# A change to a kernel

A Trainium2 kernel in Tile for eight cores. Each change is traced through the code before it is run; then its result is given, and at the end why.

## The inputs

From the reference program:

~~~python
D_MODEL = 1024
BATCH = 1
SEQ = 2048
DEPTH = 1
GRID_W = 64
CTX_LEN = 256
POOL_GROUPS = 4
POOL_GROUP_DIM = 128
POOL_WIDTH = POOL_GROUPS * POOL_GROUP_DIM
POOL_WINDOWS = (2, 4, 8, 16)
DIFF_HEADS = 4
DIFF_HEAD_DIM = 64
DIFF_WIDTH = DIFF_HEADS * 2 * DIFF_HEAD_DIM
GQA_HEADS = 8
GQA_KV_HEADS = 2
GQA_HEAD_DIM = 64
GQA_GROUP = GQA_HEADS // GQA_KV_HEADS
GQA_WIDTH = GQA_HEADS * GQA_HEAD_DIM
GQA_KV_WIDTH = GQA_KV_HEADS * GQA_HEAD_DIM
N_BRANCHES = 3
BRANCH_WIDTH = 512
IN_SPLITS = (POOL_WIDTH, POOL_WIDTH, DIFF_WIDTH, DIFF_WIDTH, DIFF_WIDTH, DIFF_WIDTH,
             GQA_WIDTH, GQA_KV_WIDTH, GQA_KV_WIDTH, GQA_WIDTH, N_BRANCHES * D_MODEL)
IN_WIDTH = 2 * POOL_WIDTH + 4 * DIFF_WIDTH + 2 * GQA_WIDTH + 2 * GQA_KV_WIDTH + N_BRANCHES * D_MODEL
ROPE_AXIS_DIM = 32
ROPE_BASE = 10000.0
Q_BLOCK = 128
NORM_EPS = 1e-6
kernel_name = "hybrid_pool_diffattn_gqa_diffusion_block"
_first_inputs = setup_float32
_narrow_inputs = setup_float32
~~~

The reference program's inputs, by name, type and shape, before any split over the cores:

~~~text
x: bfloat16 [1, 2048, 1024]
c: bfloat16 [1, 1024]
ctx: bfloat16 [1, 256, 1024]
c_ctx: bfloat16 [1024]
ada_w: bfloat16 [1, 1024, 3072]
ada_b: bfloat16 [1, 3072]
norm_g: bfloat16 [1, 1024]
w_in: bfloat16 [1, 1024, 7424]
pool_w: bfloat16 [1, 4, 128, 128]
pool_scale: bfloat16 [1, 512]
diff_q_norm: bfloat16 [1, 64]
diff_k_norm: bfloat16 [1, 64]
diff_lambda: bfloat16 [1, 4, 64]
diff_subln: bfloat16 [1, 128]
gqa_q_norm: bfloat16 [1, 64]
gqa_k_norm: bfloat16 [1, 64]
w_branch: bfloat16 [1, 3, 512, 1024]
w_out: bfloat16 [1, 1024, 1024]
~~~

## The kernel

This version passes the check below.

~~~python
import numpy as np
import concourse.bass as bass
from concourse import mybir
from concourse.kernels.custom_comms.operand import get_peer_info
from concourse.libnrt import PhysicalAddress
from concourse.replica_groups import logical_to_physical_core_id
F32 = mybir.dt.float32
BF = mybir.dt.bfloat16
FH = mybir.dt.float16
I32 = mybir.dt.int32
AF = mybir.ActivationFunctionType
OP = mybir.AluOpType
X = mybir.AxisListType.X
GROUPS = [list(range(8))]
EPS = 1e-6
ALL = ("core_a", "core_b", "hbm")
WINDOWS = (2, 4, 8, 16)
VW = 2 * 66 + 4 * 130
V1 = 132
def input_shard_spec():
    return {
        "ctx": (None, ALL, None),
        "ada_w": (None, None, ALL),
        "ada_b": (None, ALL),
    }
def _tables():
    t = np.arange(2048)
    inv = np.power(10000.0, -np.arange(0, 32, 2, dtype=np.float32) / 32.0).astype(np.float32)
    ar = (t // 64).astype(np.float32)[:, None] * inv[None]
    ac = (t % 64).astype(np.float32)[:, None] * inv[None]
    cos = np.concatenate([np.cos(ar), np.cos(ar), np.cos(ac), np.cos(ac)], 1)
    sin = np.concatenate([-np.sin(ar), np.sin(ar), -np.sin(ac), np.sin(ac)], 1)
    rope = np.stack([cos, sin], 1)
    rope = rope.reshape(8, 2, 128, 2, 64).transpose(0, 2, 1, 3, 4)
    cnt = np.zeros((4, 2048), np.float32)
    for g, w in enumerate(WINDOWS):
        left = w // 2
        right = w - 1 - left
        cnt[g] = np.minimum(t + right + 1, 2048) - np.maximum(t - left, 0)
    inv_cnt = (1.0 / cnt).reshape(4, 8, 256).transpose(1, 0, 2)
    mask = np.ones((8, 16), np.float32)
    mask[0, :8] = 0
    mask[7, 8:] = 0
    return (np.ascontiguousarray(rope.reshape(8, 128, 256), np.float32),
            np.ascontiguousarray(inv_cnt.reshape(8, 1, 1024), np.float32),
            np.ascontiguousarray(mask.reshape(8, 1, 16), np.float32))
def _route(arm, src, dst):
    base = arm.logical - arm.logical % 8
    a, b = (PhysicalAddress.from_phys(logical_to_physical_core_id(base + r, 0), node_id=0) for r in (src, dst))
    return get_peer_info(a, b)
def kernel(tc, ins, outs):
    nc = tc.nc
    V, A, G, PE, SY = nc.vector, nc.scalar, nc.gpsimd, nc.tensor, nc.sync
    out = outs[0]
    x, ctx, ada_w, ada_b = ins["x"], ins["ctx"], ins["ada_w"], ins["ada_b"]
    w_in = ins["w_in"][0].rearrange("(k p) n -> p k n", p=128)
    w_branch, w_out = ins["w_branch"], ins["w_out"]
    rope_np, cnt_np, mask_np = _tables()
    rope_d = nc.inline_tensor(rope_np, name="rope_tab")
    cnt_d = nc.inline_tensor(cnt_np, name="cnt_tab")
    mask_d = nc.inline_tensor(mask_np, name="mask_tab")
    id_d = nc.inline_tensor(np.eye(128, dtype=np.float16), name="ident_tab")
    recv = [[nc.dram_tensor(f"recv_rows{q}{h}", [7, 128, 512], BF) for h in range(2)] for q in range(2)]
    from contextlib import ExitStack
    with ExitStack() as es:
        const = es.enter_context(tc.tile_pool(name="const", bufs=1))
        sm = es.enter_context(tc.tile_pool(name="sm", bufs=4))
        wp = es.enter_context(tc.tile_pool(name="wp", bufs=6))
        pB = es.enter_context(tc.tile_pool(name="pB", bufs=3, space=bass.MemoryType.PSUM))
        pA = es.enter_context(tc.tile_pool(name="pA", bufs=1, space=bass.MemoryType.PSUM))
        es.enter_context(tc.manual_schedule(engines={mybir.EngineType.PE}))
        ee = es.enter_context(ExitStack())
        early = ee.enter_context(tc.tile_pool(name="early", bufs=1))
        wk = ee.enter_context(tc.tile_pool(name="wk", bufs=2))
        def two(name="two"):
            return pB.tile([128, 2, 512], F32, name=name, tag="s")
        def bank(name="bank", shape=(128, 512), dt=F32):
            return pB.tile(list(shape), dt, name=name, tag="s")
        cc = const.tile([128, 2, 8], BF, name="cc")
        SY.dma_start(out=cc[:, 0, :], in_=ins["c"][0].rearrange("(p k) -> p k", p=128))
        SY.dma_start(out=cc[:, 1, :], in_=ins["c_ctx"][:].rearrange("(p k) -> p k", p=128))
        aw = wp.tile([128, 8, 384], BF, name="aw", tag="wc")
        SY.dma_start(out=aw[:], in_=ada_w[0].rearrange("(p k) n -> p k n", p=128))
        ab = const.tile([1, 384], BF, name="ab")
        SY.dma_start(out=ab[:], in_=ada_b[:, :])
        xs = early.tile([48, 1024], BF, name="xs")
        SY.dma_start(out=xs[16:48, :], in_=ctx[0])
        pid = nc.sync.partition_id()
        x0 = [const.tile([128, 1024], BF, name=f"x0_{t}") for t in range(2)]
        for t in range(2):
            SY.dma_start(out=x0[t][:], in_=x[0, bass.ds(pid * 256 + t * 128, 128), :])
        SY.dma_start(out=xs[0:8, :], in_=x[0, bass.ds((pid * 256 + 2040) % 2048, 8), :])
        SY.dma_start(out=xs[8:16, :], in_=x[0, bass.ds((pid * 256 + 256) % 2048, 8), :])
        ident = const.tile([128, 128], FH, name="ident")
        SY.dma_start(out=ident[:], in_=id_d[:, :])
        RW = 1664 + 512
        rows = early.tile([1, RW], BF, name="rows")
        G.dma_start(out=rows[:, 0:1024], in_=ins["norm_g"][:, :])
        for i, nm in enumerate(("diff_k_norm", "gqa_k_norm", "diff_q_norm", "gqa_q_norm")):
            G.dma_start(out=rows[:, 1664 + 64 * i:1728 + 64 * i], in_=ins[nm][0:1, :])
        G.dma_start(out=rows[:, 1024:1536], in_=ins["pool_scale"][:, :])
        G.dma_start(out=rows[:, 1536:1664], in_=ins["diff_subln"][:, :])
        G.dma_start(out=rows[:, 1920:2176], in_=ins["diff_lambda"][0:1].rearrange("o a d -> o (a d)"))
        def wchunk(c0, n, after=None):
            if n == 512:
                w = wp.tile([128, 8, 512], BF, name="wc", tag="wc")
            else:
                w = early.tile([128, 8, n], BF, name="wn")
            if after is not None:
                V.tensor_copy(w[:, 0, 0:1], after)
            SY.dma_start(out=w[:, :, 0:n], in_=w_in[:, :, c0:c0 + n])
            return w
        ones = const.tile([128, 128], FH, name="ones")
        V.memset(ones[:], 1.0)
        onesb = const.tile([128, 128], BF, name="onesb")
        G.memset(onesb[:], 1.0)
        identb = const.tile([128, 128], BF, name="identb")
        G.tensor_copy(identb[:], ident[:])
        hls = [const.tile([128, 128], BF, name=f"hl{i}") for i in range(3)]
        for h_ in hls:
            G.memset(h_[:], 0.0)
        v_mine = const.tile([128, 2, VW], BF, name="v_mine")
        vc_mine = const.tile([32, VW], BF, name="vc_mine")
        G.memset(v_mine[:], 1.0)
        G.memset(vc_mine[:], 1.0)
        def rsqrt(ms, shape, tag):
            y = sm.tile(shape, F32, name="rs_y", tag=tag + "y")
            a = sm.tile(shape, F32, name="rs_a", tag=tag + "a")
            V.tensor_single_scalar(a[:].bitcast(I32), ms.bitcast(I32), 1, op=OP.logical_shift_right)
            V.tensor_scalar(out=y[:].bitcast(I32), in0=a[:].bitcast(I32), scalar1=-1.0, scalar2=float(0x5F3759DF), op0=OP.mult, op1=OP.add)
            for _ in range(2):
                V.tensor_mul(out=a[:], in0=y[:], in1=y[:])
                V.scalar_tensor_tensor(out=a[:], in0=a[:], scalar=-0.5, in1=ms, op0=OP.mult, op1=OP.mult)
                V.scalar_tensor_tensor(out=y[:], in0=a[:], scalar=1.5, in1=y[:], op0=OP.add, op1=OP.mult)
            return y
        th = sm.tile([128, 2, 8], F32, name="c_th")
        A.activation(th[:], cc[:], AF.Tanh, scale=0.5)
        V.tensor_scalar(out=th[:], in0=th[:], scalar1=1.0, scalar2=0.5, op0=OP.add, op1=OP.mult)
        cact = const.tile([128, 8, 2], FH, name="cact")
        V.tensor_mul(out=cact[:].rearrange("p k v -> p v k"), in0=th[:], in1=cc[:])
        adap = bank("adap")
        for j in range(3):
            for k in range(8):
                PE.matmul(adap[:, 2 * j:2 * j + 2], lhsT=aw[:, k, j * 128:(j + 1) * 128], rhs=cact[:, k, :], start=(k == 0), stop=False)
            PE.matmul(adap[:, 2 * j:2 * j + 2], lhsT=ab[0:1, j * 128:(j + 1) * 128], rhs=ones[0:1, 0:2], start=False, stop=True)
        ada_mine = const.tile([128, 6], F32, name="ada_mine")
        V.tensor_copy(ada_mine[:], adap[:, 0:6])
        ada = const.tile([128, 8, 6], F32, name="ada")
        w_dk = wchunk(1536, 512, after=ada_mine[:, 0:1])
        w_gkv = wchunk(3584, 256)
        rope = early.tile([128, 2, 2, 64], F32, name="rope")
        SY.dma_start(out=rope[:], in_=rope_d[bass.ds(pid, 1), :, :].rearrange("o p (t s d) -> (o p) t s d", t=2, s=2))
        w_dv = wchunk(2048, 512)
        w_dq = wchunk(1024, 512)
        w_gq = wchunk(3072, 512)
        hmask = const.tile([128, 16], F32, name="hmask")
        SY.dma_start(out=hmask[:], in_=mask_d[bass.ds(pid, 1), 0, :].to_broadcast([128, 16]))
        with tc.collective(replica_groups=GROUPS, shared_outs=[ada[:]], sems=1) as cc1:
            inc = cc1.remote_dma_broadcast_einops(ada[:], ada_mine[:], remote_sem=cc1.sems[0], repeat="R p f -> S p R f")
            cc1.wait_inc(cc1.sems[0], inc, acquire=[ada[:]])
        mod = ada[:].rearrange("p r (j v) -> p (r j) v", v=2)
        ss = const.tile([128, 3], F32, name="ss")
        G.memset(ss[:], 1.0)
        xr = ((x0[0], 128), (x0[1], 128), (xs, 48))
        for i, (t_, P) in enumerate(xr):
            sq = wk.tile([128, 1024], BF, name="sq", tag="sq")
            if i == 1:
                V.scalar_tensor_tensor(out=sq[:P], in0=t_[:], scalar=1.0, in1=t_[:], op0=OP.mult, op1=OP.mult, accum_out=ss[:P, i:i + 1])
            else:
                A.activation(sq[:P], t_[:], AF.Square, accum_out=ss[:P, i:i + 1])
        ms = sm.tile([128, 3], F32, name="ms")
        V.tensor_scalar(out=ms[:], in0=ss[:], scalar1=1.0 / 1024, scalar2=EPS, op0=OP.mult, op1=OP.add)
        rs = rsqrt(ms[:], [128, 3], "x")
        xn = []
        for i, (t_, P) in enumerate(xr):
            n_ = early.tile([P, 1024], FH, name=f"xn{i}")
            V.tensor_scalar_mul(out=n_[:], in0=t_[:], scalar1=rs[:P, i:i + 1])
            xn.append(n_)
        colp = bank("colp")
        for k in range(13):
            PE.matmul(colp[:, k:k + 1], lhsT=rows[0:1, k * 128:(k + 1) * 128], rhs=ones[0:1, 0:1], start=True, stop=True)
        cols = const.tile([128, 13], F32, name="cols")
        V.tensor_copy(cols[:], colp[:, 0:13])
        brp = bank("brp")
        PE.matmul(brp[:], lhsT=ones[0:1, :], rhs=rows[0:1, 1664:2176], start=True, stop=True)
        gf = early.tile([128, 4, 64], F32, name="gf")
        dl = const.tile([128, 4, 64], F32, name="dl")
        A.copy(gf[:, 0:2, :], brp[:, 0:128].rearrange("p (a d) -> p a d", d=64))
        A.activation(gf[:, 2:4, :], brp[:, 128:256].rearrange("p (a d) -> p a d", d=64), AF.Copy, scale=0.125)
        A.copy(dl[:], brp[:, 256:512].rearrange("p (a d) -> p a d", d=64))
        ra = early.tile([128, 4, 2, 64], FH, name="ra")
        rb = early.tile([128, 4, 2, 64], FH, name="rb")
        gs = early.tile([128, 4, 64], F32, name="gs")
        gv4 = gf[:].rearrange("p n (b s i) -> p (n b) s i", s=2, i=16)
        gs4 = gs[:].rearrange("p n (b s i) -> p (n b) s i", s=2, i=16)
        for s in range(2):
            G.tensor_copy(gs4[:, :, s, :], gv4[:, :, 1 - s, :])
        for n in range(4):
            G.tensor_tensor(out=ra[:, n], in0=rope[:, :, 0, :], in1=gf[:, None, n, :].to_broadcast([128, 2, 64]), op=OP.mult)
            G.tensor_tensor(out=rb[:, n], in0=rope[:, :, 1, :], in1=gs[:, None, n, :].to_broadcast([128, 2, 64]), op=OP.mult)
        sc1 = const.tile([128, 2, 8], F32, name="sc1")
        for v in range(2):
            V.scalar_tensor_tensor(out=sc1[:, v, :], in0=mod[:, 8:16, v], scalar=1.0, in1=cols[:, 0:8], op0=OP.add, op1=OP.mult)
        hT = const.tile([128, 8, 304], FH, name="hT")
        for k2 in range(4):
            hp = pB.tile([128, 2, 512], FH, name="hp", tag="s")
            for j in range(2):
                ks = slice((2 * k2 + j) * 128, (2 * k2 + j + 1) * 128)
                PE.transpose(hp[:, j, 0:128], xn[0][:, ks], ident[:])
                PE.transpose(hp[:, j, 128:256], xn[1][:, ks], ident[:])
                PE.transpose(hp[:, j, 256:304], xn[2][:, ks], ident[0:48, 0:48])
            for j in range(2):
                k = 2 * k2 + j
                if j:
                    A.activation(hT[:, k, 0:272], hp[:, j, 0:272], AF.Identity, scale=sc1[:, 0, k:k + 1], bias=mod[:, k, 0:1])
                else:
                    V.tensor_scalar(out=hT[:, k, 0:272], in0=hp[:, j, 0:272], scalar1=sc1[:, 0, k:k + 1], scalar2=mod[:, k, 0:1], op0=OP.mult, op1=OP.add)
                V.tensor_scalar(out=hT[:, k, 272:304], in0=hp[:, j, 272:304], scalar1=sc1[:, 1, k:k + 1], scalar2=mod[:, k, 1:2], op0=OP.mult, op1=OP.add)
        def proj(dst, P, lo, w, n, c0=0):
            for k in range(8):
                PE.matmul(dst, lhsT=hT[:, k, lo:lo + P], rhs=w[:, k, c0:c0 + n], start=(k == 0), stop=(k == 7))
        def rotate(src, P, heads, t, tag):
            nh = sum(n for n, _ in heads)
            raw = wk.tile([128, 640], FH, name="raw", tag="raw")
            sq = wk.tile([128, 640], F32, name="hsq", tag="hsq")
            w = nh * 64
            A.copy(raw[:P, 0:w], src)
            A.activation(sq[:P, 0:w], src, AF.Square)
            r = wk.tile([128, 640], FH, name="rot", tag=tag)
            t2 = wk.tile([128, 640], FH, name="ht2", tag="ht2")
            h0 = 0
            for n, kind in heads:
                a = raw[:P, h0 * 64:(h0 + n) * 64]
                d = r[:P, h0 * 64:(h0 + n) * 64]
                b = t2[:P, h0 * 64:(h0 + n) * 64]
                a3, d3 = (z.rearrange("p (h d) -> p h d", d=64) for z in (a, d))
                if t is None:
                    V.tensor_mul(out=d3, in0=a3, in1=gf[:P, None, kind, :].to_broadcast([P, n, 64]))
                else:
                    V.tensor_mul(out=d3, in0=a3, in1=ra[:P, None, kind, t, :].to_broadcast([P, n, 64]))
                    a5, b5 = (z.rearrange("p (h b s i) -> p h b s i", b=2, s=2, i=16) for z in (a, b))
                    r5 = rb[:P, kind, t, :].rearrange("p (b s i) -> p b s i", s=2, i=16)
                    for s in range(2):
                        G.tensor_tensor(out=b5[:, :, :, s, :], in0=a5[:, :, :, 1 - s, :], in1=r5[:, None, :, s, :].to_broadcast([P, n, 2, 16]), op=OP.mult)
                h0 += n
            return sq, r, t2
        def sums(sq, P, nh, dst):
            V.reduce_sum(dst, sq[:P, 0:nh * 64].rearrange("p (h d) -> p h d", d=64), axis=X)
        kT_mine = const.tile([128, 5, 288], FH, name="kT_mine")
        hk = const.tile([128, 3, 10], F32, name="hk")
        G.memset(hk[:], 1.0)
        krows = ((272, 32, None, 256), (0, 128, 0, 0), (128, 128, 1, 128))
        kr = []
        for i, (lo, P, t, col) in enumerate(krows):
            p = two("kp")
            proj(p[:P, 0, :], P, lo, w_dk, 512)
            proj(p[:P, 1, 0:128], P, lo, w_gkv, 128)
            sq, r, t2 = rotate(p[:P].rearrange("p a b -> p (a b)")[:, 0:640], P, ((8, 0), (2, 1)), t, f"rk{i}")
            sums(sq, P, 10, hk[:P, i, :])
            if t is not None:
                V.tensor_add(out=r[:P], in0=r[:P], in1=t2[:P])
            kr.append(r)
        V.tensor_scalar(out=hk[:], in0=hk[:], scalar1=1.0 / 64, scalar2=EPS, op0=OP.mult, op1=OP.add)
        rk = rsqrt(hk[:].rearrange("p a b -> p (a b)"), [128, 30], "k")
        def keys_out():
            kns = []
            for i, (lo, P, t, col) in enumerate(krows):
                kn = wk.tile([128, 640], FH, name="kn", tag="kn")
                V.tensor_mul(out=kn[:P].rearrange("p (h d) -> p h d", d=64), in0=kr[i][:P].rearrange("p (h d) -> p h d", d=64), in1=rk[:P, 10 * i:10 * i + 10, None].to_broadcast([P, 10, 64]))
                kp = bank("kt", (128, 5, 128), FH)
                for b in range(5):
                    PE.transpose(kp[:, b, 0:P], kn[:P, b * 128:(b + 1) * 128], ident[0:P, 0:P])
                A.copy(kT_mine[:, :, col:col + P], kp[:, :, 0:P])
        def values(lo, P, dst):
            p = two("vp")
            proj(p[:P, 0, :], P, lo, w_dv, 512)
            proj(p[:P, 1, 0:128], P, lo, w_gkv, 128, 128)
            A.copy(dst[:, V1:VW].rearrange("p (h d) -> p h d", d=130)[:, :, 0:128], p[:P, 0, :].rearrange("p (h d) -> p h d", d=128))
            A.copy(dst[:, 0:V1].rearrange("p (h d) -> p h d", d=66)[:, :, 0:64], p[:P, 1, 0:128].rearrange("p (h d) -> p h d", d=64))
        values(0, 128, v_mine[:, 0, :])
        values(128, 128, v_mine[:, 1, :])
        values(272, 32, vc_mine[:])
        keys_out()
        kT = const.tile([128, 8, 5, 288], FH, name="kT")
        v_all = const.tile([128, 8, 2, VW], BF, name="v_all")
        vc_all = const.tile([128, 2, VW], BF, name="vc_all")
        with tc.collective(replica_groups=GROUPS, shared_outs=[kT[:], v_all[:], vc_all[:]], sems=3) as c2:
            i0 = c2.remote_dma_broadcast_einops(kT[:].rearrange("p r b t -> p r (b t)"), kT_mine[:].rearrange("p b t -> p (b t)"), remote_sem=c2.sems[0], repeat="R p f -> S p R f")
            i2 = c2.remote_dma_broadcast_einops(v_all[:].rearrange("p r b t -> p r (b t)"), v_mine[:].rearrange("p b t -> p (b t)"), remote_sem=c2.sems[1], repeat="R p f -> S p R f")
            i1 = sum(c2.remote_dma_broadcast_einops(vc_all[:, j, :], vc_mine[16 * j:16 * j + 16, :], remote_sem=c2.sems[2], repeat="R p f -> S (R p) f") for j in range(2))
            c2.wait_inc(c2.sems[0], i0, acquire=[kT[:]])
            c2.wait_inc(c2.sems[1], i2, acquire=[v_all[:]])
            c2.wait_inc(c2.sems[2], i1, acquire=[vc_all[:]])
        kc = const.tile([128, 5, 2, 128], FH, name="kc")
        for b in range(5):
            V.tensor_copy(kc[:, b, :, :].rearrange("p j (r i) -> p j r i", i=16), kT[:, :, b, 256:288].rearrange("p r (j i) -> p j r i", i=16))
        qT = const.tile([128, 8, 256], FH, name="qT")
        hq = const.tile([128, 2, 2, 8], F32, name="hq")
        qr, qns = [], []
        for a, (w, kind) in enumerate(((w_dq, 2), (w_gq, 3))):
            for t in range(2):
                p = two("qp")
                proj(p[:, 0, :], 128, t * 128, w, 512)
                sq, r, t2 = rotate(p[:, 0, :], 128, ((8, kind),), t, f"rk{t}")
                sums(sq, 128, 8, hq[:, a, t, :])
                V.tensor_add(out=r[:, 0:512], in0=r[:, 0:512], in1=t2[:, 0:512])
                qr.append(r)
            hqa = hq[:, a].rearrange("p t h -> p (t h)")
            V.tensor_scalar(out=hqa, in0=hqa, scalar1=1.0 / 64, scalar2=EPS, op0=OP.mult, op1=OP.add)
            rq = rsqrt(hqa, [128, 16], "q")
            for t in range(2):
                qn = early.tile([128, 512], FH, name=f"qn{a}{t}")
                src = qr[2 * a + t][:, 0:512]
                rr = rq[:, 8 * t:8 * t + 8]
                if a == 0:
                    V.tensor_mul(out=qn[:, 0:512].rearrange("p (h d) -> p h d", d=64), in0=src.rearrange("p (h d) -> p h d", d=64), in1=rr[:, :, None].to_broadcast([128, 8, 64]))
                else:
                    for s in range(2):
                        V.tensor_mul(out=qn[:, 0:512].rearrange("p (h s d) -> p s h d", s=2, d=64)[:, s], in0=src.rearrange("p (s h d) -> p s h d", s=2, d=64)[:, s], in1=rr[:, 4 * s:4 * s + 4, None].to_broadcast([128, 4, 64]))
                qns.append((a, t, qn))
        def queries_out():
            for a, t, qn in qns:
                kp = bank("qt", (128, 4, 128), FH)
                for b in range(4):
                    PE.transpose(kp[:, b, :], qn[:, b * 128:(b + 1) * 128], ident[:])
                A.copy(qT[:, 4 * a:4 * a + 4, t * 128:(t + 1) * 128], kp[:])
        sg = const.tile([128, 12, 256], FH, name="sg")
        tg = const.tile([128, 24, 256], FH, name="tg")
        wcache = {}
        def gate_proj(p, w, hf):
            for j in range(2):
                b = 2 * hf + j
                for k in range(8):
                    PE.matmul(p[:, j * 256:(j + 1) * 256], lhsT=w[:, k, b * 128:(b + 1) * 128], rhs=hT[:, k, 0:256], start=(k == 0), stop=(k == 7))
        w_sg = [wchunk(c0, 512) for c0 in (512, 2560, 3840)]
        icnt = const.tile([128, 4, 256], F32, name="icnt")
        pw = const.tile([128, 4, 128], BF, name="pw")
        def silu_gate(br, hf, pool):
            p = bank("gate")
            gate_proj(p, w_sg[br], hf)
            tt = pool.tile([128, 512], FH, name="gth", tag="gth")
            A.activation(tt[:], p[:], AF.Tanh, scale=0.5)
            V.scalar_tensor_tensor(out=sg[:, br * 4 + 2 * hf:br * 4 + 2 * hf + 2, :].rearrange("p b t -> p (b t)"), in0=tt[:], scalar=1.0, in1=p[:], op0=OP.add, op1=OP.mult)
        def merge_gate(c6, hf):
            c0 = 4352 + 512 * c6
            p = bank("mgate")
            gate_proj(p, wcache[c0], hf)
            A.activation(tg[:, c6 * 4 + 2 * hf:c6 * 4 + 2 * hf + 2, :].rearrange("p b t -> p (b t)"), p[:], AF.Tanh, scale=0.5)
        def load_merge(c6):
            c0 = 4352 + 512 * c6
            wcache[c0] = wchunk(c0, 512)
        silu_gate(0, 0, early)
        silu_gate(0, 1, early)
        silu_gate(1, 0, early)
        silu_gate(1, 1, early)
        queries_out()
        ee.close()
        late = es.enter_context(tc.tile_pool(name="late", bufs=1, reuse_waits="tile"))
        wk = es.enter_context(tc.tile_pool(name="wk2", bufs=2, reuse_waits="tile"))
        ptp = es.enter_context(tc.tile_pool(name="ptp", bufs=3, reuse_waits="tile"))
        gb = const.tile([128, 1024], FH, name="gb")
        def gate_row():
            p = two("gb")
            for j in range(8):
                gd = wk.tile([128, 128], FH, name="gd", tag="gd")
                V.tensor_scalar(out=gd[:], in0=ident[:], scalar1=mod[:, 16 + j, 0:1], scalar2=0.5, op0=OP.mult, op1=OP.mult)
                PE.matmul(p[:, j // 4, (j % 4) * 128:(j % 4 + 1) * 128], lhsT=ones[:], rhs=gd[:], start=True, stop=True)
            A.copy(gb[:], p[:].rearrange("p a t -> p (a t)"))
        pscale = const.tile([128, 4], F32, name="pscale")
        G.tensor_scalar(out=pscale[:], in0=cols[:, 8:12], scalar1=0.5, scalar2=1.0, op0=OP.mult, op1=OP.mult)
        subln = const.tile([128, 1], F32, name="subln")
        G.tensor_scalar(out=subln[:], in0=cols[:, 12:13], scalar1=0.8 * 0.5, scalar2=1.0, op0=OP.mult, op1=OP.mult)
        lp = sm.tile([128, 2, 64], F32, name="lp")
        V.tensor_mul(out=lp[:], in0=dl[:, 0::2, :], in1=dl[:, 1::2, :])
        ls = sm.tile([128, 2], F32, name="ls")
        V.reduce_sum(ls[:], lp[:], axis=X)
        A.activation(ls[:], ls[:], AF.Exp)
        nlam = const.tile([128, 1], F32, name="nlam")
        V.scalar_tensor_tensor(out=nlam[:], in0=ls[:, 1:2], scalar=-0.2, in1=ls[:, 0:1], op0=OP.add, op1=OP.subtract)
        G.tensor_tensor(out=hT[:, :, 256:272], in0=hT[:, :, 256:272], in1=hmask[:, None, :].to_broadcast([128, 8, 16]), op=OP.mult)
        bT = [const.tile([128, 4, 256], BF, name=f"bT{i}") for i in range(3)]
        pls = {}
        w_pool = wchunk(0, 512)
        SY.dma_start(out=icnt[:], in_=cnt_d[bass.ds(pid, 1), 0, :].to_broadcast([128, 1024]).rearrange("p (g t) -> p g t", g=4))
        SY.dma_start(out=pw[:], in_=ins["pool_w"][0].rearrange("g c d -> c g d"))
        def pool_u2(g2):
            p = two("u")
            for j in range(2):
                g = 2 * g2 + j
                for k in range(8):
                    PE.matmul(p[:, j, 0:272], lhsT=w_pool[:, k, g * 128:(g + 1) * 128], rhs=hT[:, k, 0:272], start=(k == 0), stop=(k == 7))
            for j in range(2):
                pool_u(2 * g2 + j, p[:, j, :])
        def pool_u(g, p):
            win = WINDOWS[g]
            u = late.tile([128, 272], F32, name=f"u{g}")
            A.copy(u[:, 8:264], p[:, 0:256])
            A.copy(u[:, 0:8], p[:, 256:264])
            A.copy(u[:, 264:272], p[:, 264:272])
            cur, n, s = u, 272, 1
            while s < win:
                nx = wk.tile([128, 272], F32, name="ws", tag=f"ws{s.bit_length() % 2}")
                n -= s
                G.tensor_tensor(out=nx[:, 0:n], in0=cur[:, 0:n], in1=cur[:, s:s + n], op=OP.add)
                cur, s = nx, 2 * s
            st = 8 - win // 2
            a_ = late.tile([128, 256], F32, name="pa", tag="pa")
            G.tensor_tensor(out=a_[:], in0=cur[:, st:st + 256], in1=icnt[:, g, :], op=OP.mult)
            pl = late.tile([128, 256], FH, name=f"pl{g}")
            G.tensor_tensor(out=pl[:], in0=a_[:], in1=u[:, 8:264], op=OP.subtract)
            pls[g] = pl
        def pool_mix():
            p2 = two("mix")
            for g in range(4):
                PE.matmul(p2[:, g // 2, (g % 2) * 256:(g % 2 + 1) * 256], lhsT=pw[:, g, :], rhs=pls[g][:], start=True, stop=True)
            for g in range(4):
                V.scalar_tensor_tensor(out=bT[0][:, g, :], in0=p2[:, g // 2, (g % 2) * 256:(g % 2 + 1) * 256], scalar=pscale[:, g:g + 1], in1=sg[:, g, :], op0=OP.mult, op1=OP.mult)
        ysum = late.tile([128, 2, 8, 128], F32, name="ysum")
        wb = {}
        wo = {}
        def load_wo(hf):
            wo[hf] = wp.tile([128, 8, 512], BF, name="wo", tag="wc")
            SY.dma_start(out=wo[hf][:], in_=w_out[0].rearrange("(k p) n -> p k n", p=128)[:, :, hf * 512:(hf + 1) * 512])
        def load_wb(i):
            wb[i] = wp.tile([128, 4, 1024], BF, name=f"wb{i}", tag="wc")
            SY.dma_start(out=wb[i][:], in_=w_branch[0, i].rearrange("(b p) n -> p b n", p=128))
        def branch(i, qt, dst=None):
            p = two("z")
            for m in range(8):
                for c in range(4):
                    PE.matmul(p[:, m // 4, (m % 4) * 128:(m % 4 + 1) * 128], lhsT=wb[i][:, c, m * 128:(m + 1) * 128], rhs=bT[i][:, c, qt * 128:(qt + 1) * 128], start=(c == 0), stop=(c == 3))
            for mh in range(2):
                t_ = tg[:, i * 8 + mh * 4:i * 8 + mh * 4 + 4, qt * 128:(qt + 1) * 128]
                p3 = p[:, mh, :].rearrange("p (m t) -> p m t", t=128)
                acc = ysum[:, qt, mh * 4:mh * 4 + 4, :]
                if i == 0:
                    V.scalar_tensor_tensor(out=acc, in0=t_, scalar=1.0, in1=p3, op0=OP.add, op1=OP.mult)
                else:
                    z = wk.tile([128, 4, 128], F32, name="z", tag="z")
                    V.scalar_tensor_tensor(out=z[:], in0=t_, scalar=1.0, in1=p3, op0=OP.add, op1=OP.mult)
                    if dst is None:
                        G.tensor_tensor(out=acc, in0=acc, in1=z[:], op=OP.add)
                    else:
                        V.tensor_add(out=dst[:, mh * 4:mh * 4 + 4, :], in0=acc, in1=z[:])
        ys, ress = {}, {}
        def last_branch(qt):
            ys[qt] = late.tile([128, 8, 128], BF, name="y", tag="y")
            branch(2, qt, ys[qt])
        def project_out(qt):
            res = wk.tile([128, 1024], BF, name="res", tag="res")
            p = two("res")
            for hf in range(2):
                for k in range(8):
                    PE.matmul(p[:, hf, :], lhsT=ys[qt][:, k, :], rhs=wo[hf][:, k, :], start=(k == 0), stop=(k == 7))
            out4 = out[0].rearrange("(r q p) (h n) -> q h r p n", q=2, p=128, h=2)[qt]
            for hf in range(2):
                hs = slice(hf * 512, (hf + 1) * 512)
                gy = wk.tile([128, 512], F32, name="gy", tag="z")
                V.tensor_mul(out=gy[:], in0=p[:, hf, :], in1=gb[:, hs])
                V.tensor_add(out=res[:, hs], in0=gy[:], in1=x0[qt][:, hs])
            SY.dma_start(out=out[0, qt * 128:(qt + 1) * 128, :], in_=res[:])
            rq = recv[qt]
            with tc.collective(replica_groups=GROUPS, shared_outs=[rq[0][:], rq[1][:]], sems=2, alternate_barrier_sems=True) as c3:
                for arm in tc.SwitchCoreId([mybir.EngineType.Pool], n=128):
                    rank = arm.logical % 8
                    if rank == 0:
                        total = sum(_route(arm, r, 0).peer_dma_mask.bit_count() for r in range(1, 8))
                        c3.wait_entry_barrier(synchronizes=[rq[0][:], rq[1][:]])
                        for hf in range(2):
                            c3.wait_inc(c3.sems[hf], total, acquire=[rq[hf][:]])
                            G.dma_start(out=out4[hf, 1:8], in_=rq[hf][:])
                    else:
                        to = _route(arm, rank, 0)
                        for hf in range(2):
                            c3.remote_dma(rq[hf][rank - 1], res[:, hf * 512:(hf + 1) * 512], remote_sem=c3.sems[hf], pid=to.peer_pid, routing_id=to.peer_routing_id, dma_engine_mask=to.peer_dma_mask)
        units = [(qt, blk) for qt in range(2) for blk in range(8)]
        mxs, mTs, pts, avs = {}, {}, {}, {}
        ofs, onq = {}, {}
        def key_tile(kt, kb, r):
            if kt < 16:
                return kT[r, kt // 2, kb, (kt % 2) * 128:(kt % 2) * 128 + 128]
            return kc[r, kb, kt - 16, :]
        def S(i):
            u, g = divmod(i, 5)
            qt, blk = units[u]
            kb = min(blk, 4)
            n = 512 if g < 4 else 256
            if g == 0:
                mxs[u] = sm.tile([128, 2, 5], F32, name="mx", tag="mx")
            s = two("sc")
            for m in range(2):
                r = slice(64 * m, 64 * m + 64)
                rhs = kT[r, 2 * g:2 * g + 2, kb, 0:256] if g < 4 else kc[r, kb, :, :]
                PE.matmul(s[:, m, 0:n], lhsT=qT[r, blk, qt * 128:(qt + 1) * 128], rhs=rhs, start=True, stop=True)
            V.reduce_max(mxs[u][:, :, g:g + 1], s[:, :, 0:n], axis=X)
            if g == 4:
                V.tensor_reduce(out=hls[u % 3][:, 0::64], in_=mxs.pop(u)[:], axis=X, op=OP.max, negate=True)
        def spread_max(u):
            tp = bank("tp", (128, 128), BF)
            PE.transpose(tp[:], hls[u % 3][:], identb[:])
            mTs[u] = sm.tile([128, 128], BF, name="mT", tag="mT")
            A.copy(mTs[u][:], tp[:])
        def T(i):
            u, g = divmod(i, 5)
            qt, blk = units[u]
            kb = min(blk, 4)
            nt = 4 if g < 4 else 2
            st = two("st")
            hs = [slice(0, 64), slice(64, 128)]
            for m, r in enumerate(hs):
                PE.matmul(st[:, m, 0:nt * 128].rearrange("p (j q) -> p j q", q=128), lhsT=onesb[r, :], rhs=mTs[u][r, None, :].to_broadcast([64, nt, 128]), start=True, stop=False, skip_group_check=True)
            for j in range(nt):
                for m, r in enumerate(hs):
                    PE.matmul(st[:, m, j * 128:(j + 1) * 128], lhsT=key_tile(4 * g + j, kb, r), rhs=qT[r, blk, qt * 128:(qt + 1) * 128], start=False, stop=(j == nt - 1), skip_group_check=True)
            pt = ptp.tile([128, 2, 512], BF, name="pt", tag="pt")
            A.activation(pt[:, :, 0:nt * 128], st[:, :, 0:nt * 128], AF.Exp)
            pts[i] = pt
        def AV(i):
            u, g = divmod(i, 5)
            qt, blk = units[u]
            nt = 4 if g < 4 else 2
            if g == 0:
                avs[u] = pA.tile([128, 2, 512], F32, name="av", tag="av")
            av, pt = avs[u], pts.pop(i)
            for j in range(nt):
                kt = 4 * g + j
                vt = v_all[:, kt // 2, kt % 2, :] if kt < 16 else vc_all[:, kt - 16, :]
                for m in range(2):
                    v0, w = (V1 + blk * 130, 129) if blk < 4 else (m * 66, 97)
                    for hk_ in range(2):
                        r = slice(64 * hk_, 64 * hk_ + 64)
                        PE.matmul(av[:, hk_, m * 129:m * 129 + w], lhsT=pt[r, m, j * 128:(j + 1) * 128], rhs=vt[r, v0:v0 + w], start=(kt == 0 and m == 0), stop=(kt == 17), skip_group_check=True)
        def post(u):
            qt, blk = units[u]
            w = 129 if blk < 4 else 65
            av2 = wk.tile([128, 2, 2, 129], F32, name="av2", tag="av2")
            A.copy(av2[:, :, :, 0:w], avs.pop(u)[:, :, 0:258].rearrange("p a (m e) -> p a m e", m=2)[:, :, :, 0:w])
            av = wk.tile([128, 2, 129], F32, name="avh", tag="avh")
            G.tensor_tensor(out=av[:, :, 0:w], in0=av2[:, 0, :, 0:w], in1=av2[:, 1, :, 0:w], op=OP.add)
            r_ = sm.tile([128, 2], F32, name="r_", tag="r_")
            V.reciprocal(r_[:], av[:, :, w - 1])
            if blk < 4:
                t2 = wk.tile([128, 128], F32, name="ot2", tag="ot2")
                G.tensor_scalar(out=t2[:], in0=av[:, 1, 0:128], scalar1=r_[:, 1:2], scalar2=nlam[:], op0=OP.mult, op1=OP.mult)
                if blk == 0:
                    ofs[qt] = (late.tile([128, 4, 128], F32, name="o", tag="o"), sm.tile([128, 4], F32, name="oss", tag="oss"))
                o, ss = ofs[qt]
                V.scalar_tensor_tensor(out=o[:, blk, :], in0=av[:, 0, 0:128], scalar=r_[:, 0:1], in1=t2[:], op0=OP.mult, op1=OP.add)
                sq = late.tile([128, 128], F32, name="osq", tag="osq")
                A.activation(sq[:], o[:, blk, :], AF.Square, accum_out=ss[:, blk:blk + 1])
                if blk == 3:
                    ms = sm.tile([128, 4], F32, name="oms", tag="oms")
                    V.tensor_scalar(out=ms[:], in0=ss[:], scalar1=1.0 / 128, scalar2=EPS, op0=OP.mult, op1=OP.add)
                    rs = rsqrt(ms[:], [128, 4], "o")
                    on = wk.tile([128, 512], FH, name="on", tag="on")
                    for h in range(4):
                        G.tensor_scalar(out=on[:, h * 128:(h + 1) * 128], in0=o[:, h, :], scalar1=rs[:, h:h + 1], scalar2=1.0, op0=OP.mult, op1=OP.mult)
                    onq[1, qt] = on
            else:
                if blk == 4:
                    onq[2, qt] = wk.tile([128, 512], FH, name="on", tag="on")
                on = onq[2, qt]
                for m in range(2):
                    h = blk - 4 + 4 * m
                    G.tensor_scalar(out=on[:, h * 64:(h + 1) * 64], in0=av[:, m, 0:64], scalar1=r_[:, m:m + 1], scalar2=1.0, op0=OP.mult, op1=OP.mult)
        def flip(br, qt, blocks):
            n = len(blocks)
            op_ = bank("op", (128, n, 128), FH)
            for i, c in enumerate(blocks):
                PE.transpose(op_[:, i, :], onq[br, qt][:, c * 128:(c + 1) * 128], ident[:])
            d = 1 if n == 4 else 2
            s0 = slice(blocks[0], blocks[0] + (n - 1) * d + 1, d)
            g0 = slice(br * 4 + blocks[0], br * 4 + blocks[0] + (n - 1) * d + 1, d)
            V.scalar_tensor_tensor(out=bT[br][:, s0, qt * 128:(qt + 1) * 128], in0=op_[:], scalar=(subln[:] if br == 1 else 0.5), in1=sg[:, g0, qt * 128:(qt + 1) * 128], op0=OP.mult, op1=OP.mult)
        LEAD = 8
        plan = {}
        def at(step, f, *a):
            plan.setdefault(step, []).append((f, a))
        load_merge(0)
        load_merge(1)
        load_wb(0)
        load_merge(2)
        load_merge(3)
        load_wb(1)
        load_merge(4)
        load_merge(5)
        load_wb(2)
        load_wo(0)
        load_wo(1)
        fill = [(silu_gate, 2, 0, late), (silu_gate, 2, 1, late), (pool_u2, 0), (pool_u2, 1), (gate_row,)]
        fill += [(merge_gate, c6, hf) for c6 in (0, 1) for hf in range(2)]
        fill += [(pool_mix,), (branch, 0, 0), (branch, 0, 1)]
        fill += [(merge_gate, c6, hf) for c6 in (2, 3, 4, 5) for hf in range(2)]
        fill += [(branch, 1, 0), (last_branch, 0), (project_out, 0)]
        steps = [0, 1, 2, 3] + [9 + 3 * i for i in range(len(fill))]
        for qt in range(2):
            e = 40 * qt + 19 + LEAD + 1
            at(e + 5, flip, 1, qt, (0, 1, 2, 3))
            e = 40 * qt + 29 + LEAD + 1
            at(e + 3, flip, 2, qt, (0, 2))
            e = 40 * qt + 39 + LEAD + 1
            at(e + 3, flip, 2, qt, (1, 3))
        for n, f in zip(steps, fill):
            at(n, *f)
        e = 40 + 19 + LEAD + 1
        at(e + 9, branch, 1, 1)
        e = 79 + LEAD + 1
        at(e + 5, last_branch, 1)
        at(e + 8, project_out, 1)
        if True:
            for i in range(max(plan) + 1):
                t = i - LEAD
                if 0 <= t < 80:
                    T(t)
                if i < 80:
                    S(i)
                if i >= 6 and (i - 6) % 5 == 0 and (i - 6) // 5 < 16:
                    spread_max((i - 6) // 5)
                for f, a in plan.get(i, ()):
                    f(*a)
                if 0 <= t - 1 < 80:
                    AV(t - 1)
                    if (t - 1) % 5 == 4:
                        post((t - 1) // 5)
~~~

## The check

Each version is built for the chip and then run in the instruction-level simulator with its race detector on. The run must end, and the outputs must be finite and agree with the reference within bounds. A version can fail by a data race, a semaphore race, a deadlock, NaN or inf, wrong values, a read of memory that it has not written, or a refusal by the build. The simulator fills memory that was never written with NaN and refuses most reads of bytes that still belong to an earlier tile. Tile gives a tile its slot at its first write; tiles of one tag take their slots in the order in which the code first writes them, while other ready work may be reordered; a deadlock over slots is found when the kernel is built. The race detector takes semaphore waits and drains, with what follows from them, as order. Queue order serves between TensorE's matmuls and transposes, except in the row-tile case below; on another engine it does not order a compute instruction's write after an earlier compute instruction's read, whatever the distance. It also counts as data races, when nothing orders them, two engines on one PSUM bank and 32-partition quadrant, reads included; two matmuls from different row tiles of one tiling mode into one bank and quadrant; and two Pool instructions in which different Q7 cores both read or both write the same 16 partitions, the cores being counted from each operand's start partition. A wait on an engine's compute instruction covers its earlier compute instructions. Most reads of SBUF or PSUM bytes last written under another tensor's name are refused, padding included.

## Change 1, to the kernel above

~~~diff
--- before.py
+++ after.py
@@ -150,9 +150,9 @@
         w_gkv = wchunk(3584, 256)
         rope = early.tile([128, 2, 2, 64], F32, name="rope")
         SY.dma_start(out=rope[:], in_=rope_d[bass.ds(pid, 1), :, :].rearrange("o p (t s d) -> (o p) t s d", t=2, s=2))
-        w_dv = wchunk(2048, 512)
         w_dq = wchunk(1024, 512)
         w_gq = wchunk(3072, 512)
+        w_dv = wchunk(2048, 512)
         hmask = const.tile([128, 16], F32, name="hmask")
         SY.dma_start(out=hmask[:], in_=mask_d[bass.ds(pid, 1), 0, :].to_broadcast([128, 16]))
         with tc.collective(replica_groups=GROUPS, shared_outs=[ada[:]], sems=1) as cc1:
@@ -226,7 +226,7 @@
             w = nh * 64
             A.copy(raw[:P, 0:w], src)
             A.activation(sq[:P, 0:w], src, AF.Square)
-            r = wk.tile([128, 640], FH, name="rot", tag=tag)
+            r = early.tile([128, 640], FH, name="rot", tag=tag)
             t2 = wk.tile([128, 640], FH, name="ht2", tag="ht2")
             h0 = 0
             for n, kind in heads:
@@ -277,10 +277,45 @@
             proj(p[:P, 1, 0:128], P, lo, w_gkv, 128, 128)
             A.copy(dst[:, V1:VW].rearrange("p (h d) -> p h d", d=130)[:, :, 0:128], p[:P, 0, :].rearrange("p (h d) -> p h d", d=128))
             A.copy(dst[:, 0:V1].rearrange("p (h d) -> p h d", d=66)[:, :, 0:64], p[:P, 1, 0:128].rearrange("p (h d) -> p h d", d=64))
+        qT = const.tile([128, 8, 256], FH, name="qT")
+        hq = const.tile([128, 4, 8], F32, name="hq")
+        qr = []
+        def query_rows(a, w, kind, t):
+            p = two("qp")
+            proj(p[:, 0, :], 128, t * 128, w, 512)
+            sq, r, t2 = rotate(p[:, 0, :], 128, ((8, kind),), t, f"rq{a}{t}")
+            sums(sq, 128, 8, hq[:, 2 * a + t, :])
+            V.tensor_add(out=r[:, 0:512], in0=r[:, 0:512], in1=t2[:, 0:512])
+            qr.append(r)
+        query_rows(0, w_dq, 2, 0)
+        query_rows(0, w_dq, 2, 1)
+        keys_out()
+        query_rows(1, w_gq, 3, 0)
+        query_rows(1, w_gq, 3, 1)
         values(0, 128, v_mine[:, 0, :])
         values(128, 128, v_mine[:, 1, :])
         values(272, 32, vc_mine[:])
-        keys_out()
+        hqa = hq[:].rearrange("p t h -> p (t h)")
+        V.tensor_scalar(out=hqa, in0=hqa, scalar1=1.0 / 64, scalar2=EPS, op0=OP.mult, op1=OP.add)
+        rq_ = rsqrt(hqa, [128, 32], "q")
+        qns = []
+        for a in range(2):
+            for t in range(2):
+                qn = early.tile([128, 640], FH, name="qn", tag=("rk0", "rk1", "rk2", "qn3")[2 * a + t])[:, 0:512]
+                src = qr[2 * a + t][:, 0:512]
+                rr = rq_[:, 16 * a + 8 * t:16 * a + 8 * t + 8]
+                if a == 0:
+                    V.tensor_mul(out=qn.rearrange("p (h d) -> p h d", d=64), in0=src.rearrange("p (h d) -> p h d", d=64), in1=rr[:, :, None].to_broadcast([128, 8, 64]))
+                else:
+                    for s in range(2):
+                        V.tensor_mul(out=qn.rearrange("p (h s d) -> p s h d", s=2, d=64)[:, s], in0=src.rearrange("p (s h d) -> p s h d", s=2, d=64)[:, s], in1=rr[:, 4 * s:4 * s + 4, None].to_broadcast([128, 4, 64]))
+                qns.append((a, t, qn))
+        def queries_out():
+            for a, t, qn in qns:
+                kp = bank("qt", (128, 4, 128), FH)
+                for b in range(4):
+                    PE.transpose(kp[:, b, :], qn[:, b * 128:(b + 1) * 128], ident[:])
+                A.copy(qT[:, 4 * a:4 * a + 4, t * 128:(t + 1) * 128], kp[:])
         kT = const.tile([128, 8, 5, 288], FH, name="kT")
         v_all = const.tile([128, 8, 2, VW], BF, name="v_all")
         vc_all = const.tile([128, 2, VW], BF, name="vc_all")
@@ -294,36 +329,6 @@
         kc = const.tile([128, 5, 2, 128], FH, name="kc")
         for b in range(5):
             V.tensor_copy(kc[:, b, :, :].rearrange("p j (r i) -> p j r i", i=16), kT[:, :, b, 256:288].rearrange("p r (j i) -> p j r i", i=16))
-        qT = const.tile([128, 8, 256], FH, name="qT")
-        hq = const.tile([128, 2, 2, 8], F32, name="hq")
-        qr, qns = [], []
-        for a, (w, kind) in enumerate(((w_dq, 2), (w_gq, 3))):
-            for t in range(2):
-                p = two("qp")
-                proj(p[:, 0, :], 128, t * 128, w, 512)
-                sq, r, t2 = rotate(p[:, 0, :], 128, ((8, kind),), t, f"rk{t}")
-                sums(sq, 128, 8, hq[:, a, t, :])
-                V.tensor_add(out=r[:, 0:512], in0=r[:, 0:512], in1=t2[:, 0:512])
-                qr.append(r)
-            hqa = hq[:, a].rearrange("p t h -> p (t h)")
-            V.tensor_scalar(out=hqa, in0=hqa, scalar1=1.0 / 64, scalar2=EPS, op0=OP.mult, op1=OP.add)
-            rq = rsqrt(hqa, [128, 16], "q")
-            for t in range(2):
-                qn = early.tile([128, 512], FH, name=f"qn{a}{t}")
-                src = qr[2 * a + t][:, 0:512]
-                rr = rq[:, 8 * t:8 * t + 8]
-                if a == 0:
-                    V.tensor_mul(out=qn[:, 0:512].rearrange("p (h d) -> p h d", d=64), in0=src.rearrange("p (h d) -> p h d", d=64), in1=rr[:, :, None].to_broadcast([128, 8, 64]))
-                else:
-                    for s in range(2):
-                        V.tensor_mul(out=qn[:, 0:512].rearrange("p (h s d) -> p s h d", s=2, d=64)[:, s], in0=src.rearrange("p (s h d) -> p s h d", s=2, d=64)[:, s], in1=rr[:, 4 * s:4 * s + 4, None].to_broadcast([128, 4, 64]))
-                qns.append((a, t, qn))
-        def queries_out():
-            for a, t, qn in qns:
-                kp = bank("qt", (128, 4, 128), FH)
-                for b in range(4):
-                    PE.transpose(kp[:, b, :], qn[:, b * 128:(b + 1) * 128], ident[:])
-                A.copy(qT[:, 4 * a:4 * a + 4, t * 128:(t + 1) * 128], kp[:])
         sg = const.tile([128, 12, 256], FH, name="sg")
         tg = const.tile([128, 24, 256], FH, name="tg")
         wcache = {}
@@ -421,13 +426,15 @@
         def load_wo(hf):
             wo[hf] = wp.tile([128, 8, 512], BF, name="wo", tag="wc")
             SY.dma_start(out=wo[hf][:], in_=w_out[0].rearrange("(k p) n -> p k n", p=128)[:, :, hf * 512:(hf + 1) * 512])
+            for k in range(8):
+                G.tensor_tensor(out=wo[hf][:, k, :].bitcast(FH), in0=wo[hf][:, k, :], in1=gb[:, hf * 512:(hf + 1) * 512], op=OP.mult)
         def load_wb(i):
             wb[i] = wp.tile([128, 4, 1024], BF, name=f"wb{i}", tag="wc")
             SY.dma_start(out=wb[i][:], in_=w_branch[0, i].rearrange("(b p) n -> p b n", p=128))
         def branch(i, qt, dst=None):
             p = two("z")
             for m in range(8):
-                for c in range(4):
+                for c in ((0, 2, 1, 3) if i == 2 else range(4)):
                     PE.matmul(p[:, m // 4, (m % 4) * 128:(m % 4 + 1) * 128], lhsT=wb[i][:, c, m * 128:(m + 1) * 128], rhs=bT[i][:, c, qt * 128:(qt + 1) * 128], start=(c == 0), stop=(c == 3))
             for mh in range(2):
                 t_ = tg[:, i * 8 + mh * 4:i * 8 + mh * 4 + 4, qt * 128:(qt + 1) * 128]
@@ -448,17 +455,13 @@
             branch(2, qt, ys[qt])
         def project_out(qt):
             res = wk.tile([128, 1024], BF, name="res", tag="res")
-            p = two("res")
-            for hf in range(2):
-                for k in range(8):
-                    PE.matmul(p[:, hf, :], lhsT=ys[qt][:, k, :], rhs=wo[hf][:, k, :], start=(k == 0), stop=(k == 7))
             out4 = out[0].rearrange("(r q p) (h n) -> q h r p n", q=2, p=128, h=2)[qt]
             for hf in range(2):
+                p = bank("res")
+                for k in range(8):
+                    PE.matmul(p[:], lhsT=ys[qt][:, k, :], rhs=wo[hf][:, k, :].bitcast(FH), start=(k == 0), stop=(k == 7))
                 hs = slice(hf * 512, (hf + 1) * 512)
-                gy = wk.tile([128, 512], F32, name="gy", tag="z")
-                V.tensor_mul(out=gy[:], in0=p[:, hf, :], in1=gb[:, hs])
-                V.tensor_add(out=res[:, hs], in0=gy[:], in1=x0[qt][:, hs])
-            SY.dma_start(out=out[0, qt * 128:(qt + 1) * 128, :], in_=res[:])
+                V.tensor_add(out=res[:, hs], in0=p[:], in1=x0[qt][:, hs])
             rq = recv[qt]
             with tc.collective(replica_groups=GROUPS, shared_outs=[rq[0][:], rq[1][:]], sems=2, alternate_barrier_sems=True) as c3:
                 for arm in tc.SwitchCoreId([mybir.EngineType.Pool], n=128):
@@ -473,6 +476,7 @@
                         to = _route(arm, rank, 0)
                         for hf in range(2):
                             c3.remote_dma(rq[hf][rank - 1], res[:, hf * 512:(hf + 1) * 512], remote_sem=c3.sems[hf], pid=to.peer_pid, routing_id=to.peer_routing_id, dma_engine_mask=to.peer_dma_mask)
+            SY.dma_start(out=out[0, qt * 128:(qt + 1) * 128, :], in_=res[:])
         units = [(qt, blk) for qt in range(2) for blk in range(8)]
         mxs, mTs, pts, avs = {}, {}, {}, {}
         ofs, onq = {}, {}
@@ -526,7 +530,7 @@
                 kt = 4 * g + j
                 vt = v_all[:, kt // 2, kt % 2, :] if kt < 16 else vc_all[:, kt - 16, :]
                 for m in range(2):
-                    v0, w = (V1 + blk * 130, 129) if blk < 4 else (m * 66, 97)
+                    v0, w = (V1 + blk * 130, 129) if blk < 4 else (m * 66, 65)
                     for hk_ in range(2):
                         r = slice(64 * hk_, 64 * hk_ + 64)
                         PE.matmul(av[:, hk_, m * 129:m * 129 + w], lhsT=pt[r, m, j * 128:(j + 1) * 128], rhs=vt[r, v0:v0 + w], start=(kt == 0 and m == 0), stop=(kt == 17), skip_group_check=True)
@@ -536,12 +540,14 @@
             av2 = wk.tile([128, 2, 2, 129], F32, name="av2", tag="av2")
             A.copy(av2[:, :, :, 0:w], avs.pop(u)[:, :, 0:258].rearrange("p a (m e) -> p a m e", m=2)[:, :, :, 0:w])
             av = wk.tile([128, 2, 129], F32, name="avh", tag="avh")
-            G.tensor_tensor(out=av[:, :, 0:w], in0=av2[:, 0, :, 0:w], in1=av2[:, 1, :, 0:w], op=OP.add)
+            V.tensor_add(out=av[:, :, 0:w], in0=av2[:, 0, :, 0:w], in1=av2[:, 1, :, 0:w])
             r_ = sm.tile([128, 2], F32, name="r_", tag="r_")
             V.reciprocal(r_[:], av[:, :, w - 1])
             if blk < 4:
+                r2 = sm.tile([128, 1], F32, name="r2", tag="r2")
+                V.tensor_mul(out=r2[:], in0=r_[:, 1:2], in1=nlam[:])
                 t2 = wk.tile([128, 128], F32, name="ot2", tag="ot2")
-                G.tensor_scalar(out=t2[:], in0=av[:, 1, 0:128], scalar1=r_[:, 1:2], scalar2=nlam[:], op0=OP.mult, op1=OP.mult)
+                A.activation(t2[:], av[:, 1, 0:128], AF.Copy, scale=r2[:])
                 if blk == 0:
                     ofs[qt] = (late.tile([128, 4, 128], F32, name="o", tag="o"), sm.tile([128, 4], F32, name="oss", tag="oss"))
                 o, ss = ofs[qt]
@@ -554,7 +560,7 @@
                     rs = rsqrt(ms[:], [128, 4], "o")
                     on = wk.tile([128, 512], FH, name="on", tag="on")
                     for h in range(4):
-                        G.tensor_scalar(out=on[:, h * 128:(h + 1) * 128], in0=o[:, h, :], scalar1=rs[:, h:h + 1], scalar2=1.0, op0=OP.mult, op1=OP.mult)
+                        A.activation(on[:, h * 128:(h + 1) * 128], o[:, h, :], AF.Copy, scale=rs[:, h:h + 1])
                     onq[1, qt] = on
             else:
                 if blk == 4:
@@ -562,7 +568,7 @@
                 on = onq[2, qt]
                 for m in range(2):
                     h = blk - 4 + 4 * m
-                    G.tensor_scalar(out=on[:, h * 64:(h + 1) * 64], in0=av[:, m, 0:64], scalar1=r_[:, m:m + 1], scalar2=1.0, op0=OP.mult, op1=OP.mult)
+                    A.activation(on[:, h * 64:(h + 1) * 64], av[:, m, 0:64], AF.Copy, scale=r_[:, m:m + 1])
         def flip(br, qt, blocks):
             n = len(blocks)
             op_ = bank("op", (128, n, 128), FH)
~~~

### Trace

1. Hunks in order.
 - `w_dv = wchunk(2048, 512)` moves after `w_gq`. Tag "wc", 6 slots.
 - `rotate` takes `r` from `early` (1 slot per tag) instead of `wk` (2 slots).
 - The query block moves ahead of `values` and the collective. `hq` becomes [128,4,8], with tags rq00 to rq11. One rsqrt covers 32 columns, and `qn` sits in tags rk0, rk1, rk2, qn3. `keys_out()` moves between the query rows.
 - The old query block is removed.
 - `load_wo` gains eight Pool multiplies of `wo[hf]` by `gb`, in place, output bitcast to FH.
 - `branch` takes c in order 0, 2, 1, 3 for i == 2.
 - `project_out` uses one PSUM bank per half, drops the `gb` multiply, and moves its own output DMA after the collective.
 - `AV` width goes from 97 to 65 for blk ≥ 4.
 - `post` moves an add to V and scalings to A, with a new `r2` in `sm`.

2. Weight order. First writes of "wc" now run aw, w_dk, w_dq, w_gq, w_dv, w_sg0, then w_sg1 in a freed slot. The consumers are dk, dq, gq, dv in that order, so six slots hold the set and aw is done at `adap`. No cycle.

3. `r` with one slot. The keys use rk0, rk1, rk2 once each, and the queries use rq00, rq01, rq10, rq11 once each, so no `r` waits on another. `qn` retakes rk0 to rk2. Their last readers are the `V.tensor_mul` into `kn` in `keys_out()`, now written before the `qn` block, so the releases precede the new first writes. `kn` rotates through two `wk` slots, freed by PE transposes issued inside the same call. The `qn` write covers columns 0:512 on 128 partitions, and the transposes read exactly those. qn3 is fresh. Space: three tags of two 1280-byte slots plus four 1024-byte tiles (11776) become eight 1280-byte tiles (10240). It shrinks.

4. `hq` indices. `hq[:, 2 * a + t, :]` for (a,t) = (0,0), (0,1), (1,0), (1,1) fills rows 0 to 3 and flattens to columns 0 to 31. `rr` starts at 16a+8t: 0, 8, 16, 24. All 32 are written by `reduce_sum` before the `tensor_scalar`. For a = 1, `rr[:, 4*s:4*s+4]` pairs with src heads 4s to 4s+3, as before. `qr[2*a+t]` follows the append order. Values hold.

5. `load_wo`. The added line is `G.tensor_tensor(out=wo[hf][:, k, :].bitcast(FH), in0=wo[hf][:, k, :], in1=gb[:, ...])`. Legality: all operands are in SBUF and 2 bytes wide, and the in-place write lands on the element just read, with each core on its own partitions. `rhs=...bitcast(FH)` with a BF `lhsT` mixes two 16-bit formats, as `aw` with `cact` does. The question is who writes `gb` before this read. The only writer is `A.copy(gb[:], p[:]...)` inside `gate_row`.

6. When each is written into the program. `gb = const.tile(...)` only names the tile. `gate_row` is called nowhere directly. It appears in `fill = [..., (pool_u2, 1), (gate_row,)]` at index 4. With `steps = [0, 1, 2, 3] + [9 + 3 * i ...]`, that index maps to step 9, so it runs in `for i in range(max(plan) + 1)` at i = 9. `load_wo(0)` and `load_wo(1)` are called straight away, after `load_wb(2)` and before `fill` is even built. So 16 Pool instructions, k = 0..7 for hf = 0 and then hf = 1, read all 1024 columns of `gb` before any instruction that writes it exists.

7. Could dependency tracking rescue it? Tile follows read-after-write through the access history in the order the code writes. At the read there is no earlier write of `gb`, so no edge makes the multiply wait for `gate_row`. The later `A.copy` is a write after these reads, so the tracked edge points the other way: the copy waits for the multiplies. The reads therefore meet a tile whose bytes nothing has filled under its name. Before the change the first `gb` reader was `project_out(0)`, last in `fill` and after step 9. This is a finding, independent of engine timing.

8. Could the reversed edge also block? The order of "wc" first writes puts wo0 at index 18 and wo1 at 19, counting aw as 0. With six slots, wo1 needs 14 earlier tiles released, up to merge 3, whose gates PE runs after `gate_row`. Meanwhile the `p` of `gate_row` would hold one of three "s" slots until the copy runs. Two slots remain for S, T and the gates, and nothing before `project_out(0)` needs `gb`. A stall over slots is possible if slots cannot rotate around the held one, but the lines do not make it certain. The unwritten read is certain.

9. `project_out`. `bank("res")` is one bank in a two-bank slot. Each half starts with k == 0 and stops with k == 7. `V.tensor_add` has one PSUM input and one SBUF input, which the Trainium skill's PSUM page allows for VectorE. The late output DMA only reads `res`, as the remote DMA does. Rank 0's `out4[hf, 1:8]` rows are disjoint from its own r = 0 rows.

10. `branch` order 0, 2, 1, 3 still starts at c == 0 and ends at c == 3. `AV` at width 65 writes columns 0:65 and 129:194; `post` reads w = 65 of each, all written. For m = 1 at kt = 0 the bits were cleared by m = 0's start in the same bank, so it overwrites, the rule the Trainium skill's PSUM page gives. The two row halves go to separate banks.

11. `post`. `r2` is written by V from `r_` and `nlam`, both earlier. `A.activation(..., AF.Copy, scale=r2[:])` uses a [128,1] pointer scale, which the ScalarE page allows for ACTIVATE. The factor r·nlam is the same product. The `on` scalings keep their indices.

12. Weighing. Everything outside `load_wo` closes. The premature `gb` read holds on every schedule. Its consequence could be reported as NaN after the multiply, as a slot cycle, or as a refusal by the build, but the first thing wrong is a read of a tile that has not been written. Forecast: failure by reading unwritten memory.

Verdict before the run: it reads memory that it has not written, or goes out of bounds (chance of passing: 3 in 100).

### Result

The version read memory that it had not written, or went out of bounds.

~~~text
concourse.bass_interp.WorkerFailure: Worker process crashed during simulation: 1 (exit code 1), 2 (exit code 1), 3 (exit code 1), 4 (exit code 1), 5 (exit code 1), 6 (exit code 1), 7 (exit code 1), 8 (exit code 1)
Worker 1 raised RuntimeError: Attempt to read data for sbuf tensor gb_759 (id: 108) accessed memory that's uninitialized
(The other workers' errors are in this exception's `raised`, and on stderr.)
~~~

## Trying a fix

Steps 5 to 7 found it: `gb_759` is `gb`, read by the Pool multiplies of `load_wo` before `gate_row` is written. Those multiplies must follow `gate_row`, planned at step 9. Planning both `load_wo` calls at step 10 keeps the TensorE order and the "wc" order.

~~~diff
--- before.py
+++ after.py
@@ -592,6 +592,6 @@
         load_merge(5)
         load_wb(2)
-        load_wo(0)
-        load_wo(1)
+        at(10, load_wo, 0)
+        at(10, load_wo, 1)
         fill = [(silu_gate, 2, 0, late), (silu_gate, 2, 1, late), (pool_u2, 0), (pool_u2, 1), (gate_row,)]
         fill += [(merge_gate, c6, hf) for c6 in (0, 1) for hf in range(2)]
~~~

At step 10 the multiplies come after the copy into all 1024 columns of `gb`, so Tile makes them wait for it. No later tile takes tag "wc"; `wo` stays at indices 18 and 19. The slot for `wo1` needs merge 3, last read at step 42, while `project_out(0)` runs at step 63, so no cycle appears. The remaining risk is a fault hidden so far, such as values after the in-place FH rewrite or the moved output DMA. Chance of passing: 85 in 100.

The patched version passed the check.

The run confirms that planning both `load_wo` calls at step 10 passes the check; the patched version was not run on a chip. It cures the fault: the Pool multiplies are now traced after the copy that fills `gb`, and Tile makes them wait for it. The loads are traced later than before, though their slots come free only after step 10. By the code, leaving them in place and planning only the multiplies after step 9 should also serve.

## Why change 1 failed

The deciding rule comes from the code and the message: Tile takes dependencies in the order in which the code writes the accesses, so a read traced before its only write gets unwritten bytes. The earlier passing kernel read `gb` only in `project_out`, after `gate_row`. By the code a chip would be harmed too (not run): `wo` would be scaled by leftover bytes.

The trace in hindsight. The forecast was right, by the right cause. Steps 5 to 7 decided it, and their 16 multiplies and 1024 columns recount correctly.

Step 8 is false in "nothing before `project_out(0)` needs `gb`": after the change the 16 multiplies are the readers, and `project_out` no longer reads `gb` at all. Its slot indices 18 and 19, and the 14 earlier tiles, are right.

Step 8's stall was a guess about slot rotation. The run reached simulation, so the build reported no such deadlock. In the patched version the copy precedes the multiplies, so that reversed edge is gone.

To carry over. When a change adds a read of a tile to a helper, compare where the helper is called with where the function that writes that tile is called: in Tile a read traced before its only write does not wait for it.
